# A change to a kernel

A Trainium2 kernel in raw Bass. Each change is traced through the code before it is run; then its result is given, and at the end why.

## The inputs

From the reference program:

~~~python
D_MODEL = 1024
BATCH = 1
SEQ = 512
DEPTH = 2
HEAD_DIM = 64
N_HEADS_MIX = D_MODEL // HEAD_DIM
H_MOBA = N_HEADS_MIX // 4
H_NSA = N_HEADS_MIX // 2
H_SB = N_HEADS_MIX - H_MOBA - H_NSA
D_MIX = N_HEADS_MIX * HEAD_DIM
ROT_DIM = HEAD_DIM // 4
ROPE_THETA = 500000.0
Q_BLOCK = 128
MOBA_BLOCK = 256
MOBA_TOPK = 3
NSA_KV_HEADS = 2
NSA_GROUP = H_NSA // NSA_KV_HEADS
NSA_CMP_LEN = 32
NSA_CMP_STRIDE = 16
NSA_CMP_HIDDEN = 256
NSA_SLC_BLOCK = 64
NSA_SLC_TOPN = 16
NSA_WINDOW = 512
NSA_FORCE_SCORE = 1e4
MEM_TOKENS = 256
X_HEADS = 4
X_HEAD_DIM = D_MODEL // X_HEADS
D_FF = 2816
CONV_WIDTH = 3
MAX_POS_OFFSET = 4096
EPS = 1e-6
NEG = -1e30
PROJ_SIZES = (H_MOBA * HEAD_DIM,) * 3 + (H_NSA * HEAD_DIM,) + (NSA_KV_HEADS * HEAD_DIM,) * 6 + (3 * H_NSA,) + (H_SB * HEAD_DIM,) * 3
D_PROJ = sum(PROJ_SIZES)
kernel_name = 'hybrid_moba_nsa_stickbreaking_block'
~~~

The reference program's inputs, by name, type and shape:

~~~text
x: float32 [1, 512, 1024]
mem: float32 [1, 256, 1024]
positions: int32 [1, 512]
norm_mix_pre: float32 [2, 1024]
norm_mix_post: float32 [2, 1024]
w_in: float32 [2, 1024, 2840]
w_out: float32 [2, 1024, 1024]
cmp_pe_k: float32 [2, 32, 64]
cmp_pe_v: float32 [2, 32, 64]
cmp_wk1: float32 [2, 2048, 256]
cmp_wk2: float32 [2, 256, 64]
cmp_wv1: float32 [2, 2048, 256]
cmp_wv2: float32 [2, 256, 64]
norm_x_pre: float32 [2, 1024]
norm_x_post: float32 [2, 1024]
norm_mem: float32 [2, 1024]
x_wq: float32 [2, 1024, 1024]
x_wk: float32 [2, 1024, 1024]
x_wv: float32 [2, 1024, 1024]
x_wo: float32 [2, 1024, 1024]
norm_ffn_pre: float32 [2, 1024]
norm_ffn_post: float32 [2, 1024]
ffn_w_up: float32 [2, 1024, 5632]
ffn_conv_w: float32 [2, 3, 2816]
ffn_conv_b: float32 [2, 2816]
ffn_w_down: float32 [2, 2816, 1024]
~~~

## The kernel

This version passes the check below. Parts that the changes do not touch are left out, as marked.

~~~python
import numpy as np
import concourse.bass as bass
from concourse import mybir
from contextlib import ExitStack
F32 = mybir.dt.float32
F32R = mybir.dt.float32r
I32 = mybir.dt.int32
ACT = mybir.ActivationFunctionType
ALU = mybir.AluOpType
AX = mybir.AxisListType
P = 128
D = 1024
S = 512
T = S // P
KD = D // P
DEPTH = 2
HD = 64
# ... lines 18 to 23 left out
NCMP = 31
CMPP = 32
MQ, MK, MV = 0, 256, 512
NQ, NKC, NVC, NKS, NVS, NKW, NVW = 768, 1280, 1408, 1536, 1664, 1792, 1920
NG, SQ, SK, SV = 2048, 2072, 2328, 2584
RING = 2
UW = 2048
U_IN, U_CMP, U_OUT, U_XK, U_XV, U_XQ, U_XO, U_UP, U_DOWN = 0, 12, 16, 20, 24, 28, 32, 36, 58
# ... lines 32 to 55 stand in the diff
    return vec[l].unsqueeze(0).broadcast_to([P, vec.shape[1]])
class Signal:
    def __init__(self, sem, per_layer, start=0):
        self.sem, self.per_layer, self.start, self.seen = sem, per_layer, start, 0
    def at(self, l, n):
        return l * self.per_layer + (n + self.start)
def build(nc, x, mem, positions, norm_mix_pre, norm_mix_post, w_in, w_out, cmp_pe_k, cmp_pe_v,
# ... lines 63 to 66 left out
    with ctx:
        place = [(nc.sbuf_base + 63) // 64 * 64]
        def region(nbytes):
            at = place[0]
            place[0] += (nbytes + 31) // 32 * 32
            assert place[0] <= nc.sbuf_usable_end, place
            return at
        def view(name, shape, dt, offset):
            return nc.alloc_sbuf_tensor_at(name, shape, dt, offset=offset)
        def new(name, shape, dt=F32):
            return view(name, shape, dt, region(int(np.prod(shape[1:])) * 4))
        raw = new("raw", [P, RING, UW])
        w_hi = new("w_hi", [P, RING, UW], F32R)
        w_lo = new("w_lo", [P, RING, UW], F32R)
        h = new("h", [P, T, D])
        X = region(2 * KD * S * 4)
        a_hi = view("a_hi", [P, KD, S], F32R, X)
# ... lines 84 to 89 stand in the diff
        m_lo = view("m_lo", [P, KD, MEM], F32R, Y + 8192)
        xqT = view("xqT", [P, KD, S], F32, Y + 16384)
        xkT = view("xkT", [P, KD, MEM], F32, Y + 32768)
        gain_row = view("gain_row", [P, D], F32, Y + 40960)
        gT = view("gT", [P, NF, S], F32, Y)
        R = region(T * D * 4)
        rows = view("rows", [P, T, D], F32, R)
        oT = view("oT", [P, KD, S], F32, R)
        rope_tmp = view("rope_tmp", [P, 4, T * 64], F32, R)
        twice = view("twice", [P, T, 4, 2, HD], F32, R + 4096)
        xb = view("xb", [P, 16 * 62], F32, R)
        xb_hi = view("xb_hi", [P, 16 * 62], F32R, R + 3968)
# ... lines 102 to 108 stand in the diff
        vec_a, vec_b = vec_rows[:, 0, :], vec_rows[:, 1, :]
        M = region(2 * D * 4)
# ... lines 111 to 119 stand in the diff
        xprob = view("xprob", [P, 2, MEM], F32, W)
        xprobT = view("xprobT", [P, 2, 2, S], F32, W + 4096)
        conv = view("conv", [P, 3, S], F32, W)
        gel = view("gel", [P, 3, S], F32, W + 3 * S * 4)
        stage = view("stage", [P, 5, P], F32, W)
        ident = new("ident", [P, P])
        ident_r = new("ident_r", [P, P], F32R)
        causal = new("causal", [P, P], F32R)
        strictT = new("strictT", [P, P], F32R)
        strict_mul = new("strict_mul", [P, P])
        neg_tri = new("neg_tri", [P, P])
        neg_ones = new("neg_ones", [P, P])
        cmp_mask = new("cmp_mask", [P, T, CMPP], F32R)
        cmp_valid = new("cmp_valid", [P, T])
        vecs = new("vecs", [P, 152])
        sums = new("sums", [P, 40])
        est = new("est", [P, 40])
        rstd = new("rstd", [P, 40])
        nt = new("nt", [P, 2])
        eps_t = new("eps_t", [P, 1])
# ... lines 140 to 146 stand in the diff
        rden = new("rden", [P, 8])
        pos_i = view("pos_i", [P, 5], I32, R)
        pos_f = view("pos_f", [P, 5], F32, R + 32)
        ang = view("ang", [P, 2, 40], F32, R + 64)
        turns = view("turns", [P, 2, 40], F32, R + 64 + 320)
        banks = ctx.enter_context(nc.psum_tensor("banks", [P, 8 * 512], F32))
        def bank(b, n=512, at=0, rows_=P):
            return banks[0:rows_, b * 512 + at:b * 512 + at + n]
        signals = {}
        def signal(name, per_layer, start=0):
            s = Signal(ctx.enter_context(nc.semaphore(name)), per_layer, start)
            signals[name] = s
            return s
# ... lines 160 to 164 left out
        dve_chain, act_chain = plain("dve_chain"), plain("act_chain")
# ... lines 166 to 184 left out
        mT_psum = signal("mT_psum", KD)
        mT_hi = signal("mT_hi", KD)
        mT_lo = signal("mT_lo", KD)
# ... lines 188 to 198 left out
        cgT_ready = signal("cgT_ready", 2)
        cmp2_psum = signal("cmp2_psum", 2)
        kc_roped = signal("kc_roped", 1)
        vc_ready = signal("vc_ready", 1)
        kcT_psum = signal("kcT_psum", 1)
        kcT_ready = signal("kcT_ready", 1)
# ... lines 205 to 207 left out
        sb_log = signal("sb_log", 4)
        sb_prob = signal("sb_prob", 4)
        sb_pv = signal("sb_pv", 2)
        qk = signal("qk", NI)
        maxed = signal("maxed", NI)
# ... lines 213 to 220 stand in the diff
        o_lo = signal("o_lo", 4)
        out_psum = signal("out_psum", 9)
        xk_ready = signal("xk_ready", 4)
        xv_psum = signal("xv_psum", 3)
        xv_ready = signal("xv_ready", 4)
# ... lines 226 to 243 left out
        def inc(ins, s):
            made[id(s)] = made.get(id(s), 0) + 1
            return ins.then_inc(s.sem, 1)
        def unit_source(l, u):
            if u < U_CMP:
                c, kh = divmod(u, 2)
# ... lines 250 to 280 left out
        def wait_unit(eng, l, u):
            eng.wait_ge(unit_used.sem, unit_used.at(l, u + 1))
        def wait_proj(eng, l, c, t):
            if t < 3:
                eng.wait_ge(proj_psum.sem, proj_psum.at(l, 3 * c + t + 1))
            else:
                wait_unit(eng, l, U_IN + 2 * c + 1)
        def wait_out(eng, l, post, t):
            if t < 3:
                eng.wait_ge(out_psum.sem, out_psum.at(l, 3 * post + t + 1))
            else:
                wait_unit(eng, l, (U_XK, U_UP, UNITS)[post] - 1)
        def wait_xv(eng, l, b):
            if b < 3:
                eng.wait_ge(xv_psum.sem, xv_psum.at(l, b + 1))
            else:
                wait_unit(eng, l, U_XQ - 1)
        def wait_cols(eng, l, done, n, u, m):
            if m == 0:
                eng.wait_ge(done.sem, done.at(l, n + 1))
            else:
                wait_unit(eng, l, u)
        def proj_parts(c, t):
            b = c % 2 * 4 + t
            pairs = proj[:, t, NQ:NQ + 512].rearrange("p (m g d) -> p g m d", g=2, d=HD)
            if c == 1:
                return [(bank(b, 256), proj[:, t, MV:MV + 256]),
                        (bank(b, 256, 256).rearrange("p (m d) -> p m d", d=HD), pairs[:, 0])]
            if c == 2:
                return [(bank(b, 256).rearrange("p (m d) -> p m d", d=HD), pairs[:, 1]),
# ... lines 311 to 334 stand in the diff
            sp.dma_start(h[:], x[0].rearrange("(t p) d -> p t d", p=P)).then_inc(pro_x, 16)
            with sp.Fori(0, DEPTH) as l:
                for u in range(UNITS):
                    sp.wait_ge(lo_made.sem, l * UNITS + (u + 1))
                    sp.dma_start(unit_view(raw, u), unit_source(l, u)).then_inc(raw_landed[u % RING], 16)
# ... lines 340 to 343 left out
        def _(pool):
            def link(ins, n):
                ins.then_inc(pro_pool, 1)
                pool.wait_ge(pro_pool, n)
            link(pool.memset(stage[:, 0:4, :], 0.0), 1)
            pool.memset(vec_rows[:], 0.0).then_inc(pro_pool, 1)
            pool.memset(ident[:], 0.0).then_inc(pro_pool, 1)
# ... lines 351 to 353 left out
            pool.memset(kcT[:], 0.0).then_inc(pro_pool, 1)
            link(pool.memset(cmp_valid[:], 1.0), 8)
            pool.affine_select(out=ident[:], in_=ident[:], compare_op=ALU.not_equal, fill=1.0, base=0,
# ... lines 357 to 361 left out
            pool.affine_select(out=stage[:, 3, :].rearrange("p (t j) -> p t j", t=T),
                               in_=stage[:, 3, :].rearrange("p (t j) -> p t j", t=T),
                               compare_op=ALU.is_ge, fill=NEG, base=-31,
                               pattern=[[P, T], [-16, CMPP]], channel_multiplier=1).then_inc(pro_pool, 1)
# ... lines 366 to 371 left out
            pool.tensor_copy(ident_r[:], ident[:]).then_inc(pro_pool, 1)
            pool.tensor_copy(causal[:], stage[:, 1, :]).then_inc(pro_pool, 1)
            pool.tensor_copy(strictT[:], stage[:, 2, :]).then_inc(pro_pool, 1)
            pool.tensor_copy(cmp_mask[:].rearrange("p t j -> p (t j)"), stage[:, 3, :]).then_inc(pro_pool, 1)
# ... lines 376 to 378 left out
            pool.memset(den[:], 0.0).then_inc(pro_const, 1)
# ... lines 380 to 386 left out
        def _(act):
            count = [0]
            def link(ins):
                count[0] += 1
                ins.then_inc(act_chain, 1)
                act.wait_ge(act_chain, count[0])
# ... lines 393 to 398 left out
            act.dma_start(pos_i[0:NCMP, 4:5],
                          positions[:, 16:S].rearrange("b (j c) -> (b j) c", c=16)[:, 15:16], allow_slow_non_contiguous=True).then_inc(pro_pos, 16)
# ... lines 401 to 407 left out
            with act.Fori(0, DEPTH) as l:
# ... lines 409 to 417 left out
                def hi_parts(inst, gain):
                    for k in range(KD):
                        act.wait_ge(aT_psum.sem, aT_psum.at(l, KD * inst + k + 1))
                        scale = vecs[:, gain + k:gain + k + 1] if gain is not None else 1.0
# ... lines 422 to 433 left out
                for vec in (norm_mix_pre, norm_x_pre, norm_mem, norm_ffn_pre):
                    act.dma_start(vec_a[g:g + 8, :], vec[l].rearrange("(k p) -> k p", p=P)).then_inc(vecs_landed.sem, 16)
                    g += 8
                for vec in (cmp_pe_k, cmp_pe_v):
                    act.dma_start(vec_a[g:g + 16, :], vec[l].rearrange("(q a) d -> q (a d)", a=2)).then_inc(vecs_landed.sem, 16)
# ... lines 439 to 450 left out
                for c in range(6):
                    cast_to(2 * c + 3)
                    for t in (0, 1):
                        wait_proj(act, l, c, t)
                        for src, dst in proj_parts(c, t):
                            ins = act.activation(dst, src, ACT.Copy)
# ... lines 457 to 460 left out
                inc(act.activation(gates[:], proj[:, :, NG:NG + 24], ACT.Exp, scale=-1.0), gated)
                act.wait_ge(blk_psum.sem, blk_psum.at(l, 4))
                for i, w in enumerate((cmp_wk2, cmp_wv2)):
                    act.dma_start(w2[:, i], w[l].rearrange("(c p) n -> p c n", p=P)).then_inc(w2_landed.sem, 16)
                for b in range(4, 18, 2):
                    act.wait_ge(blk_psum.sem, blk_psum.at(l, b + 1))
                    i = b - 4
                    dst = qT[:, i, :] if i < 8 else kT[:, i - 8, :]
                    inc(act.activation(dst, bank(blk_bank(b)), ACT.Copy, scale=HD ** -0.5 if i < 8 else 1.0), blk_act)
                for i in range(2):
                    cast_to(U_CMP + 2 * i + 3)
                    wait_unit(act, l, U_CMP + 2 * i + 1)
# ... lines 473 to 494 stand in the diff
                    link(act.activation(tmp, src, ACT.Abs))
                    link(act.activation(tmp, tmp, ACT.Exp, scale=-1.0))
                    inc(act.activation(tmp, tmp, ACT.Ln, bias=1.0), sb_l)
                def sb_exp(hh):
                    act.wait_ge(sb_log.sem, sb_log.at(l, hh + 1))
                    inc(act.activation(sb_tmp[:, hh, :], banks[:, 1536 * (hh % 2):1536 * (hh % 2) + SB_ALL], ACT.Exp), sb_prob)
                sb_softplus(0)
                sb_softplus(1)
                sb_exp(0)
                sb_softplus(2)
# ... lines 505 to 513 stand in the diff
                act.dma_start(gain_row[:], row_broadcast(norm_mix_post, l)).then_inc(gain_landed[0].sem, 16)
                for k in range(KD):
                    act.wait_ge(mT_psum.sem, mT_psum.at(l, k // 2 * 2 + 2))
                    inc(act.activation(m_hi[:, k, :], bank(k // 2, MEM, k % 2 * MEM), ACT.Copy,
                                       scale=vecs[:, 16 + k:17 + k]), mT_hi)
# ... lines 519 to 522 left out
                act.dma_start(gain_row[:], row_broadcast(norm_x_post, l)).then_inc(gain_landed[1].sem, 16)
                cast_to(U_XO + 2)
                def copy_xT(i):
# ... lines 526 to 528 left out
                    inc(act.activation(xprobT[:, i // 4 % 2, :, P * (i % 4):P * (i % 4) + P],
                                       bank(2 + i % 2, MEM).rearrange("p (m q) -> p m q", m=2), ACT.Copy), xpT_ready)
                def hi_o(j):
                    act.wait_ge(xo_psum.sem, xo_psum.at(l, j + 1))
                    inc(act.activation(a_hi[:, j, :], bank(4 + j % 4), ACT.Copy), xo_hi)
                for i in range(16):
# ... lines 535 to 537 left out
                    inc(act.activation(xprob[:, i % 2, :], bank(i % 2, MEM), ACT.Exp,
                                       bias=neg_max[:, i % 8:i % 8 + 1], accum_out=den[:, i % 8:i % 8 + 1]), xexped)
# ... lines 540 to 548 left out
                act.dma_start(gain_row_ffn[:], row_broadcast(norm_ffn_post, l)).then_inc(gain_landed[2].sem, 16)
# ... lines 550 to 552 left out
                for f in range(NF):
# ... lines 554 to 557 left out
                    inc(act.activation(gel[:, f % 3, :], conv[:, f % 3, :], ACT.Gelu_apprx_tanh,
                                       bias=vecs[:, 130 + f:131 + f]), gelued)
# ... lines 560 to 570 left out
        def _(dve):
            count = [0]
            def link(ins):
                count[0] += 1
                ins.then_inc(dve_chain, 1)
                dve.wait_ge(dve_chain, count[0])
# ... lines 577 to 613 left out
            dve.sem_clear(dve_chain)
            count[0] = 0
            dve.memset(sums[:], 0.0).then_inc(h_done.sem, 1)
            with dve.Fori(0, DEPTH) as l:
# ... lines 618 to 624 left out
                def lo_parts(inst, gain):
                    for k in range(KD):
                        dve.wait_ge(aT_hi.sem, aT_hi.at(l, KD * inst + k + 1))
# ... lines 628 to 633 left out
                def post_and_pre(post, pre, gain):
                    dve.wait_ge(gain_landed[post].sem, gain_landed[post].at(l, 16))
                    for t in range(T + 1):
                        if t < T:
# ... lines 638 to 640 left out
                            link(dve.scalar_tensor_tensor(rows[:, t, :], banks[:, 1024 * t:1024 * t + 1024], rstd[:, c:c + 1],
                                                          gain[:], ALU.mult, ALU.mult))
                            inc(dve.tensor_tensor(h[:, t, :], h[:, t, :], rows[:, t, :], ALU.add), h_done)
                        if pre is not None and t:
# ... lines 645 to 648 left out
                for t in range(2):
                    dve.wait_ge(mem_est.sem, mem_est.at(l, t + 1))
                    newton(32 + t)
                    inc(dve.tensor_scalar(mem_rows[:, t, :], mem_rows[:, t, :], rstd[:, 32 + t:33 + t], None, ALU.mult), mem_normed)
                def rope_heads(col, n, table_heads):
                    dve.wait_ge(proj_act.sem, proj_act.at(l, 2 * ((col + 64 * n - 1) // 512) + 2))
                    dst = proj[:, :, col:col + 64 * n].rearrange("p t (m d) -> p t m d", d=HD)
                    shape = [P, T, n, 8]
                    cs = cos_t[:, 0:4, :].unsqueeze(2).broadcast_to(shape)
                    sn = sin_t[:, 0:4, :].unsqueeze(2).broadcast_to(shape)
                    tmp = [rope_tmp[:, i, 0:T * n * 8].rearrange("p (t m d) -> p t m d", t=T, d=8) for i in range(4)]
                    inc(rope(dst, cs, sn, tmp), roped)
                    dve.wait_ge(roped.sem, roped.at(l, table_heads))
                for c in range(6):
                    for t in (2, 3):
                        wait_proj(dve, l, c, t)
                        for src, dst in proj_parts(c, t):
                            ins = dve.tensor_copy(dst, src)
# ... lines 667 to 670 left out
                    if c == 2:
                        rope_heads(NQ, 8, 2)
                    if c == 3:
                        rope_heads(NKS, 2, 3)
                        rope_heads(NKW, 2, 4)
# ... lines 676 to 681 stand in the diff
                        wait_unit(dve, l, U_CMP + 1)
                    for g in range(2):
                        for a in range(2):
                            pp = slice(64 * a, 64 * a + 64)
                            src = banks[pp, 512 * (2 * i + g):512 * (2 * i + g) + 512].rearrange("p (j r) -> p r j", r=16)
                            dst = xb[pp, :].rearrange("p (q g j) -> p q g j", q=16, g=2)
                            for half in range(2):
                                q = slice(8 * half, 8 * half + 8)
                                pe = vecs[pp, 32 + 16 * i + 8 * half:40 + 16 * i + 8 * half].unsqueeze(2).broadcast_to([64, 8, NCMP])
                                ins = dve.tensor_tensor(dst[:, q, g, :], src[:, a:16:2, half:half + NCMP], pe, ALU.add)
                    link(ins)
                    link(dve.tensor_copy(xb_hi[:], xb[:]))
                    inc(dve.tensor_tensor(xb_lo[:], xb[:], xb_hi[:].bitcast(F32), ALU.subtract), xb_ready)
                    if i == 0:
                        for b in range(5, 18, 2):
                            dve.wait_ge(blk_psum.sem, blk_psum.at(l, b + 1))
                            j = b - 4
                            if j < 8:
                                inc(dve.tensor_scalar(qT[:, j, :], bank(blk_bank(b)), HD ** -0.5, None, ALU.mult), blk_dve)
                            else:
                                inc(dve.tensor_copy(kT[:, j - 8, :], bank(blk_bank(b))), blk_dve)
                def compressed(step):
                    i, part = divmod(step, 2)
                    if part == 0:
                        dve.wait_ge(cgT_psum.sem, cgT_psum.at(l, i + 1))
# ... lines 707 to 747 stand in the diff
                    dve.wait_ge(sb_l.sem, sb_l.at(l, hh + 1))
                    if hh >= 2:
                        dve.wait_ge(sb_log.sem, sb_log.at(l, hh - 1))
                    sp = sb_sp[:, hh % 2, :]
                    link(dve.scalar_tensor_tensor(sp, banks[:, 1536 * (hh % 2):1536 * (hh % 2) + SB_ALL], 0.0,
                                                  sb_tmp[:, hh, :], ALU.max, ALU.add))
                    for k in range(T):
                        s = slice(SB_OFF[k], SB_OFF[k] + P)
                        ins = dve.tensor_tensor(sp[:, s], sp[:, s], strict_mul[:], ALU.mult)
                    inc(ins, sb_masked)
                for j in range(4):
                    dve.wait_ge(o_hi.sem, o_hi.at(l, j + 1))
                    inc(dve.tensor_tensor(a_lo[:, 2 * j:2 * j + 2, :], oT[:, 2 * j:2 * j + 2, :],
                                          a_hi[:, 2 * j:2 * j + 2, :].bitcast(F32), ALU.subtract), o_lo)
                for k in range(KD):
                    dve.wait_ge(mT_hi.sem, mT_hi.at(l, k // 2 * 2 + 2))
                    inc(dve.scalar_tensor_tensor(m_lo[:, k, :], bank(k // 2, MEM, k % 2 * MEM), vecs[:, 16 + k:17 + k],
                                                 m_hi[:, k, :].bitcast(F32), ALU.mult, ALU.subtract), mT_lo)
# ... lines 766 to 773 left out
                for m in range(KD):
                    wait_cols(dve, l, xq_psum, m // 2, U_XQ + m // 2, m % 2)
                    inc(dve.tensor_scalar(xqT[:, m, :], bank(m % 4), 256 ** -0.5, None, ALU.mult), xq_ready)
                def xscale(i):
                    dve.wait_ge(xexped.sem, xexped.at(l, i + 1))
                    r = rden[:, i % 8:i % 8 + 1]
                    link(dve.reciprocal(r, den[:, i % 8:i % 8 + 1]))
# ... lines 781 to 802 left out
                for f in range(NF + 1):
                    if f < NF:
                        jp, b = divmod(f, 2)
                        src = banks[:, 512 * (jp % 2 * 4 + b):512 * (jp % 2 * 4 + b) + 512]
# ... lines 807 to 822 left out
                dve.sem_clear(dve_chain)
                count[0] = 0
        @block.tensor
        def _(pe):
# ... lines 827 to 831 left out
            with pe.Fori(0, DEPTH) as l:
# ... lines 833 to 835 left out
                def transpose_rows(inst):
                    for k in range(KD):
                        if k >= 4:
                            pe.wait_ge(aT_lo.sem, aT_lo.at(l, KD * inst + k - 3))
# ... lines 840 to 866 left out
                for c in range(6):
                    for kh in range(2):
                        u = U_IN + 2 * c + kh
                        hi, lo = unit(u)
                        for t in range(T):
                            if c >= 2 and kh == 0:
                                done = proj_act if t < 2 else proj_dve
                                pe.wait_ge(done.sem, done.at(l, 2 * (c - 2) + t % 2 + 1))
                            for k in range(4):
                                if c == 0 and t == 0 or c == 1 and kh == 0 and t == 0 and k == 0:
                                    pe.wait_ge(aT_lo.sem, aT_lo.at(l, 4 * kh + k + 1 if c == 0 else KD))
# ... lines 878 to 889 left out
                for b, col in enumerate([None] * 4 + pairs_q + pairs_k + [NKS, NKW]):
                    if b == 8:
                        pe.wait_ge(xb_ready.sem, xb_ready.at(l, 1))
                    if b >= 10:
                        done = blk_act if b % 2 == 0 else blk_dve
                        pe.wait_ge(done.sem, done.at(l, (b - 10) // 2 + 1))
                    for t in range(T):
                        src = twice[:, t, b].rearrange("p a d -> p (a d)") if b < 4 else proj[:, t, col:col + P]
                        ins = pe.transpose(bank(blk_bank(b), P, P * t), src, ident[:])
# ... lines 899 to 901 left out
                for i in range(2):
                    pe.wait_ge(xb_ready.sem, xb_ready.at(l, i + 1))
                    for kh in range(2):
                        u = U_CMP + 2 * i + kh
                        hi, lo = unit(u)
                        for k in range(8):
                            q = 8 * kh + k
                            st = slice(62 * q, 62 * q + 62)
# ... lines 910 to 912 left out
                def compressed(step):
                    i, part = divmod(step, 2)
                    if part == 0:
# ... lines 916 to 918 left out
                        for c in range(2):
                            ins = pe.transpose(bank(7, P, P * c), cg[:, i, P * c:P * c + P], ident[:])
                        inc(ins, cgT_psum)
                        if i:
                            inc(pe.transpose(bank(7, NCMP, 384), kc_rows[0:NCMP].rearrange("p g d -> p (g d)"), ident[0:NCMP, 0:NCMP]), kcT_psum)
                    else:
                        pe.wait_ge(w2_landed.sem, w2_landed.at(l, 32))
# ... lines 926 to 990 stand in the diff
                def sb_bank(hh, k, n, at=0):
                    c = 1536 * (hh % 2) + SB_OFF[k] + at
                    return banks[:, c:c + n]
                def sb_scores(hh):
                    b0, pair = 64 * (hh % 2), hh // 2
                    if hh >= 2:
                        pe.wait_ge(sb_prob.sem, sb_prob.at(l, hh - 1))
                    for k in range(T):
                        ins = pe.matmul(sb_bank(hh, k, SB_W[k]), kT[b0:b0 + HD, 2 + pair, P * k:P * k + P],
                                        qT[b0:b0 + HD, 6 + pair, P * k:S], start=k < 3, stop=True, skip_group_check=True)
                    inc(ins, sb_z)
                def sb_logs(hh):
                    sp = sb_sp[:, hh % 2, :]
                    pe.wait_ge(sb_masked.sem, sb_masked.at(l, hh + 1))
                    for k in range(T):
                        pe.matmul(sb_bank(hh, k, P), ident_r[:], strictT[:], start=False, stop=False, skip_group_check=True)
                        ins = pe.matmul(sb_bank(hh, k, SB_W[k]), neg_tri[:], sp[:, SB_OFF[k]:SB_OFF[k] + SB_W[k]],
                                        start=False, stop=False, skip_group_check=True)
                        for j in range(k + 1, T):
                            ins = pe.matmul(sb_bank(hh, k, SB_W[j], P * (j - k)), neg_ones[:], sp[:, SB_OFF[j]:SB_OFF[j] + SB_W[j]],
                                            start=False, stop=False, skip_group_check=True)
                    inc(ins, sb_log)
                def sb_values(m):
                    pe.wait_ge(sb_prob.sem, sb_prob.at(l, 2 * m + 2))
                    for k in range(T):
                        for hp in range(2):
                            hh = 2 * m + hp
                            ins = pe.matmul(bank(6 + m, S - P * k, P * k)[HD * hp:HD * hp + HD], proj[:, k, SV + HD * hh:SV + HD * hh + HD],
                                            sb_tmp[:, hh, SB_OFF[k]:SB_OFF[k] + SB_W[k]], start=k == 0, stop=k == T - 1)
                    inc(ins, sb_pv)
# ... lines 1021 to 1035 left out
                pe.wait_ge(mT_lo.sem, mT_lo.at(l, KD))
                pe.wait_ge(oT_done.sem, oT_done.at(l, 8))
# ... lines 1038 to 1075 left out
                def xscores(i):
                    head, t = divmod(i, 4)
# ... lines 1078 to 1090 left out
                def xvalues(head):
                    pe.wait_ge(xpT_ready.sem, xpT_ready.at(l, 4 * head + 4))
# ... lines 1093 to 1140 left out
~~~

## The check

Each version is built for the chip and then run in the instruction-level simulator with its race detector on. The run must end, and the outputs must be finite and agree with the reference within bounds. A version can fail by a data race, a semaphore race, a deadlock, NaN or inf, wrong values, a read of memory that it has not written, or a refusal by the build. The simulator fills memory that was never written with NaN and refuses most reads of bytes that still belong to an earlier tile.

## Change 1, to the kernel above

~~~diff
--- before.py
+++ after.py
@@ -32,24 +32,27 @@
 UNITS = 70
 assert UNITS % RING == 0
 IN_W = [512] * 5 + [280]
-GROUPS = [(m, "moba") for m in range(2)] + [(m, k) for m in range(2, 6) for k in ("cmp", "sel", "win")]
-GI = 2 * T
-NI = GI * len(GROUPS)
-LAG_T, LAG_COPY, LAG_PV = 3, 4, 12
+GROUPS = [(m, "moba") for m in range(2)] + [(m, k) for m in range(2, 6) for k in ("sel", "cmp", "win")]
+ITEMS = [(g, t, hp) for g, (_, kind) in enumerate(GROUPS)
+         for t in range(1 if kind == "cmp" else T) for hp in range(1 if kind == "cmp" else 2)]
+NI = len(ITEMS)
+LAST = [max(i for i in range(NI) if ITEMS[i][0] == g) for g in range(len(GROUPS))]
+LAG_SCALE, LAG_T, LAG_COPY, LAG_V = 2, 3, 4, 6
+PIECES = sorted((LAST[g] + LAG_V + (6 if kind == "cmp" else 2 * k), g, k)
+                for g, (_, kind) in enumerate(GROUPS) for k in range(1 if kind == "cmp" else T))
+STEPS = PIECES[-1][0] + 1
+PROBS = 5
 PT_STEP, PT_ALL = 512, 3 * 512 + P
 SB_OFF = [0, 512, 1024, 896]
 SB_W = [512, 384, 256, 128]
 SB_ALL = 1280
-def item(i):
-    g, r = divmod(i, GI)
-    return (*GROUPS[g], r // 2, r % 2)
+def full_groups(g):
+    return sum(kind != "cmp" for _, kind in GROUPS[:g])
 def item_keys(i):
-    _, kind, t, _ = item(i)
-    return CMPP if kind == "cmp" else P * (t + 1)
+    g, t, _ = ITEMS[i]
+    return 2 * T * CMPP if GROUPS[g][1] == "cmp" else P * (t + 1)
 def blk_bank(b):
     return b if b < 4 else (4, 5, 6, 7, 0, 1)[(b - 4) % 6]
-def row_broadcast(vec, l):
-    return vec[l].unsqueeze(0).broadcast_to([P, vec.shape[1]])
 def down_pieces(i):
     return [2 * i, 2 * i + 1] if i < 10 else [10 + i]
 def row_broadcast(vec, l):
@@ -84,6 +87,8 @@
         a_lo = view("a_lo", [P, KD, S], F32R, X + KD * S * 4)
         qT = view("qT", [P, 8, S], F32, X)
         kT = view("kT", [P, 6, S], F32, X + KD * S * 4)
+        cprobT = view("cprobT", [P, 2, 2, P], F32, X + (KD + 6) * S * 4)
+        vc_rows = view("vc_rows", [P, 2, HD], F32, X + (KD + 7) * S * 4)
         Y = region(T * NPROJ * 4)
         proj = view("proj", [P, T, NPROJ], F32, Y)
         m_hi = view("m_hi", [P, KD, MEM], F32R, Y)
@@ -102,7 +107,7 @@
         xb_lo = view("xb_lo", [P, 16 * 62], F32R, R + 7936)
         w2 = view("w2", [P, 2, 2, HD], F32, R + 11904)
         cg = view("cg", [P, 2, 256], F32, R + 12928)
-        cgT = view("cgT", [P, 2, 62], F32, R + 14976)
+        cgT = view("cgT", [P, 2, 2, T, CMPP], F32, R + 8192)
         kc_rows = view("kc_rows", [32, 2, HD], F32, R + 15488)
         rope_tmp2 = view("rope_tmp2", [32, 4, 16], F32, R + 16000)
         vec_rows = view("vec_rows", [P, 2, P], F32, R + 8192)
@@ -111,9 +116,9 @@
         mem_rows = view("mem_rows", [P, 2, D], F32, M)
         xv = view("xv", [P, 2, D], F32, M)
         gain_row_ffn = view("gain_row_ffn", [P, D], F32, M)
-        W = region(4 * PT_ALL * 4 + 4 * S * 4)
+        W = region(4 * PT_ALL * 4 + PROBS * S * 4)
         probT = view("probT", [P, 4, PT_ALL], F32, W)
-        prob = view("prob", [P, 4, S], F32, W + 4 * PT_ALL * 4)
+        prob = view("prob", [P, PROBS, S], F32, W + 4 * PT_ALL * 4)
         sb_sp = view("sb_sp", [P, 2, SB_ALL], F32, W)
         sb_tmp = view("sb_tmp", [P, 4, SB_ALL], F32, W + 2 * SB_ALL * 4)
         squares = view("squares", [P, D], F32, W)
@@ -140,7 +145,9 @@
         cos_t = new("cos_t", [P, 5, 8])
         sin_t = new("sin_t", [P, 5, 8])
         kcT = new("kcT", [P, CMPP])
-        vc_rows = new("vc_rows", [32, 2, HD])
+        cmp_gates = new("cmp_gates", [P, T, 8])
+        c_max = new("c_max", [P, 2, T])
+        c_den = new("c_den", [P, 2, T])
         gates = new("gates", [P, T, 24])
         neg_max = new("neg_max", [P, 8])
         den = new("den", [P, 8])
@@ -213,8 +220,7 @@
         exped = signal("exped", NI)
         scaled = signal("scaled", NI)
         pT_psum = signal("pT_psum", NI)
-        pT_act = signal("pT_act", NI // 2)
-        pT_dve = signal("pT_dve", NI // 2)
+        pT_copied = signal("pT_copied", NI)
         pv = signal("pv", len(GROUPS))
         oT_done = signal("oT_done", 8)
         o_hi = signal("o_hi", 4)
@@ -311,24 +317,12 @@
                         (bank(b, 256, 256).rearrange("p (m d) -> p m d", d=HD).unsqueeze(2).broadcast_to([P, 4, 2, HD]),
                          twice[:, t])]
             return [(bank(b, IN_W[c]), proj[:, t, 512 * c:512 * c + IN_W[c]])]
-        CMP_STEPS = [3, 6, 9, 12]
-        def copy_T(eng, l, i, done):
-            _, kind, t, hp = item(i)
-            g = i // GI
-            eng.wait_ge(pT_psum.sem, pT_psum.at(l, i + 1))
-            if g >= 2:
-                eng.wait_ge(pv.sem, pv.at(l, g - 1))
-            buf = probT[:, 2 * (g % 2) + hp, :]
-            if kind == "cmp":
-                src, dst = bank(3 + i % 3, P, 0, CMPP), buf[0:CMPP, P * t:P * t + P]
-            else:
-                src = bank(3 + i % 3, P * (t + 1)).rearrange("p (k q) -> p k q", q=P)
-                dst = buf[:, P * t:P * t + 384 * t + P].rearrange("p (k q) -> p k q", q=P)[:, 0:3 * t + 1:3, :] if t else \
-                    buf[:, 0:P].rearrange("p (k q) -> p k q", q=P)
-            if done is pT_act:
-                inc(eng.activation(dst, src, ACT.Copy), done)
-            else:
-                inc(eng.tensor_copy(dst, src), done)
+        CMP_STEPS = [3, 7, 11, 15]
+        def pt_bank(i):
+            return 3 + i % 3
+        def probs(i):
+            p = prob[:, i % PROBS, 0:item_keys(i)]
+            return p.rearrange("p (h t j) -> p h t j", h=2, j=CMPP) if GROUPS[ITEMS[i][0]][1] == "cmp" else p
         block = ctx.enter_context(nc.Block())
         @block.sync
         def _(sp):
@@ -473,22 +467,43 @@
                     inc(act.activation(cg[0:62, i, :], bank(4 + i, 256, 0, 62), ACT.Gelu_apprx_tanh), cmp_gelu)
                 cast_to(U_OUT + 2)
                 act.preload_act_table_set("natural_log_exp_and_others")
-                def copy_o(m, b, done, n):
+                def copy_o(m, done, n):
                     act.wait_ge(done.sem, done.at(l, n))
-                    inc(act.activation(oT[:, m, :], bank(b), ACT.Copy), oT_done)
-                for i in range(NI + LAG_PV):
+                    inc(act.activation(oT[:, m, :], bank(6 + m % 2), ACT.Copy), oT_done)
+                def exponentials(i):
+                    act.wait_ge(maxed.sem, maxed.at(l, i + 1))
+                    if i >= PROBS:
+                        act.wait_ge(pT_psum.sem, pT_psum.at(l, i - PROBS + 1))
+                    if GROUPS[ITEMS[i][0]][1] == "cmp":
+                        inc(act.activation(probs(i), probs(i), ACT.Exp), exped)
+                    else:
+                        inc(act.activation(probs(i), bank(i % 3, item_keys(i)), ACT.Exp,
+                                           bias=neg_max[:, i % 8:i % 8 + 1], accum_out=den[:, i % 8:i % 8 + 1]), exped)
+                def copy_T(i):
+                    g, t, hp = ITEMS[i]
+                    kind = GROUPS[g][1]
+                    act.wait_ge(pT_psum.sem, pT_psum.at(l, i + 1))
+                    if kind == "cmp":
+                        if g >= 6:
+                            act.wait_ge(pv.sem, pv.at(l, g - 5))
+                        src, dst = bank(pt_bank(i), 2 * P).rearrange("p (h q) -> p h q", h=2), cprobT[:, g // 3 % 2]
+                    else:
+                        turn = full_groups(g)
+                        if turn >= 2:
+                            last = max(j for j in range(g) if full_groups(j) == turn - 2 and GROUPS[j][1] != "cmp")
+                            act.wait_ge(pv.sem, pv.at(l, last + 1))
+                        buf = probT[:, 2 * (turn % 2) + hp, :]
+                        src = bank(pt_bank(i), P * (t + 1)).rearrange("p (k q) -> p k q", q=P)
+                        dst = buf[:, P * t:P * t + 384 * t + P].rearrange("p (k q) -> p k q", q=P)[:, 0:3 * t + 1:3 if t else 1, :]
+                    inc(act.activation(dst, src, ACT.Copy), pT_copied)
+                for i in range(STEPS + 1):
                     if i < NI:
-                        n = item_keys(i)
-                        act.wait_ge(maxed.sem, maxed.at(l, i + 1))
-                        if i >= 4:
-                            act.wait_ge(pT_psum.sem, pT_psum.at(l, i - 3))
-                        inc(act.activation(prob[:, i % 4, 0:n], bank(i % 3, n), ACT.Exp,
-                                           bias=neg_max[:, i % 8:i % 8 + 1], accum_out=den[:, i % 8:i % 8 + 1]), exped)
-                    if 0 <= i - LAG_COPY < NI and (i - LAG_COPY) % 2 == 0:
-                        copy_T(act, l, i - LAG_COPY, pT_act)
-                    g, r = divmod(i - LAG_PV, GI)
-                    if r == 1 and g >= 0 and (g == len(GROUPS) - 1 or GROUPS[g][0] != GROUPS[g + 1][0]):
-                        copy_o(GROUPS[g][0], 6 + GROUPS[g][0] % 2, pv, g + 1)
+                        exponentials(i)
+                    if 0 <= i - LAG_COPY < NI:
+                        copy_T(i - LAG_COPY)
+                    for step, g, k in PIECES:
+                        if step == i - 1 and k == T - 1 and GROUPS[g][1] in ("moba", "win"):
+                            copy_o(GROUPS[g][0], pv, g + 1)
                 def sb_softplus(hh):
                     src, tmp = banks[:, 1536 * (hh % 2):1536 * (hh % 2) + SB_ALL], sb_tmp[:, hh, :]
                     act.wait_ge(sb_z.sem, sb_z.at(l, hh + 1))
@@ -505,9 +520,9 @@
                 sb_exp(1)
                 sb_softplus(3)
                 sb_exp(2)
-                copy_o(6, 6, sb_pv, 1)
+                copy_o(6, sb_pv, 1)
                 sb_exp(3)
-                copy_o(7, 7, sb_pv, 2)
+                copy_o(7, sb_pv, 2)
                 act.wait_ge(oT_done.sem, oT_done.at(l, 8))
                 for j in range(4):
                     inc(act.activation(a_hi[:, 2 * j:2 * j + 2, :], oT[:, 2 * j:2 * j + 2, :], ACT.Copy), o_hi)
@@ -676,6 +691,8 @@
                 dve.wait_ge(gated.sem, gated.at(l, 1))
                 link(dve.tensor_scalar(gates[:], gates[:], 1.0, None, ALU.add))
                 link(dve.reciprocal(gates[:], gates[:]))
+                link(dve.tensor_tensor(cmp_gates[:], gates[:].rearrange("p t (h c) -> p t h c", c=3)[:, :, :, 0],
+                                       cmp_valid[:].unsqueeze(2).broadcast_to([P, T, 8]), ALU.mult))
                 for i in range(2):
                     dve.wait_ge(blk_psum.sem, blk_psum.at(l, 4))
                     if i:
@@ -707,41 +724,64 @@
                         if i:
                             dve.wait_ge(kcT_psum.sem, kcT_psum.at(l, 1))
                             inc(dve.tensor_copy(kcT[:, 0:NCMP], bank(7, NCMP, 384)), kcT_ready)
-                        inc(dve.tensor_copy(cgT[:], bank(7, 256).rearrange("p (c j) -> p c j", c=2)[:, :, 0:62]), cgT_ready)
+                        src = bank(7, 256).rearrange("p (c j) -> p c j", c=2)[:, :, 0:62].rearrange("p c (g j) -> p c g j", g=2)
+                        for c in range(2):
+                            ins = dve.tensor_copy(cgT[:, c, :, :, 0:NCMP], src[:, c].unsqueeze(2).broadcast_to([P, 2, T, NCMP]))
+                        inc(ins, cgT_ready)
                     else:
                         dve.wait_ge(cmp2_psum.sem, cmp2_psum.at(l, i + 1))
-                        src = bank(7, 128, 256, NCMP).rearrange("p (g d) -> p g d", g=2)
+                        src = bank(7, 128, 256).rearrange("p (g d) -> p g d", g=2)
                         if i == 0:
-                            link(dve.tensor_copy(kc_rows[0:NCMP], src))
+                            link(dve.tensor_copy(kc_rows[0:NCMP], src[0:NCMP]))
                             shape = [NCMP, 2, 8]
                             cs = cos_t[0:NCMP, 4:5, :].broadcast_to(shape)
                             sn = sin_t[0:NCMP, 4:5, :].broadcast_to(shape)
                             tmp = [rope_tmp2[0:NCMP, j, :].rearrange("p (g d) -> p g d", g=2) for j in range(4)]
                             inc(rope(kc_rows[0:NCMP], cs, sn, tmp), kc_roped)
                         else:
-                            inc(dve.tensor_copy(vc_rows[0:NCMP], src), vc_ready)
-                def scale(i):
-                    m, kind, t, hp = item(i)
-                    n = item_keys(i)
+                            inc(dve.tensor_copy(vc_rows[:], src), vc_ready)
+                def row_max(i):
+                    dve.wait_ge(qk.sem, qk.at(l, i + 1))
+                    if GROUPS[ITEMS[i][0]][1] == "cmp":
+                        src = bank(i % 3, item_keys(i)).rearrange("p (h t j) -> p h t j", h=2, j=CMPP)
+                        if i >= PROBS:
+                            dve.wait_ge(pT_psum.sem, pT_psum.at(l, i - PROBS + 1))
+                        link(dve.tensor_reduce(c_max[:], src, AX.X, ALU.max))
+                        inc(dve.tensor_tensor(probs(i), src, c_max[:].unsqueeze(3).broadcast_to([P, 2, T, CMPP]), ALU.subtract), maxed)
+                    else:
+                        inc(dve.tensor_reduce(neg_max[:, i % 8:i % 8 + 1], bank(i % 3, item_keys(i)), AX.X, ALU.max, negate=True), maxed)
+                def row_sum(i):
+                    g = ITEMS[i][0]
+                    m, kind = GROUPS[g]
                     dve.wait_ge(exped.sem, exped.at(l, i + 1))
-                    link(dve.reciprocal(rden[:, i % 8:i % 8 + 1], den[:, i % 8:i % 8 + 1]))
-                    r = rden[:, i % 8:i % 8 + 1]
-                    if kind == "moba":
-                        ins = dve.tensor_scalar(prob[:, i % 4, 0:n], prob[:, i % 4, 0:n], r, None, ALU.mult)
+                    if kind == "cmp":
+                        link(dve.tensor_reduce(c_den[:], probs(i), AX.X, ALU.add))
+                        link(dve.reciprocal(c_den[:], c_den[:]))
+                        ins = dve.tensor_tensor(c_den[:], c_den[:], cmp_gates[:, :, 2 * m - 4:2 * m - 2].rearrange("p t h -> p h t"), ALU.mult)
                     else:
-                        c = 3 * (2 * m + hp - 4) + ("cmp", "sel", "win").index(kind)
-                        if kind == "cmp":
-                            link(dve.tensor_tensor(r, r, cmp_valid[:, t:t + 1], ALU.mult))
-                        ins = dve.tensor_scalar(prob[:, i % 4, 0:n], prob[:, i % 4, 0:n], r, gates[:, t, c:c + 1], ALU.mult, ALU.mult)
+                        ins = dve.reciprocal(rden[:, i % 8:i % 8 + 1], den[:, i % 8:i % 8 + 1])
+                    count[0] += 1
+                    ins.then_inc(dve_chain, 1)
+                def scale(i, sum_made):
+                    g, t, hp = ITEMS[i]
+                    m, kind = GROUPS[g]
+                    dve.wait_ge(dve_chain, sum_made)
+                    if kind == "cmp":
+                        ins = dve.tensor_tensor(probs(i), probs(i), c_den[:].unsqueeze(3).broadcast_to([P, 2, T, CMPP]), ALU.mult)
+                    elif kind == "moba":
+                        ins = dve.tensor_scalar(probs(i), probs(i), rden[:, i % 8:i % 8 + 1], None, ALU.mult)
+                    else:
+                        c = 3 * (2 * m + hp - 4) + (1 if kind == "sel" else 2)
+                        ins = dve.tensor_scalar(probs(i), probs(i), rden[:, i % 8:i % 8 + 1], gates[:, t, c:c + 1], ALU.mult, ALU.mult)
                     inc(ins, scaled)
-                for i in range(NI + LAG_COPY):
+                for i in range(NI + LAG_SCALE):
+                    if i >= LAG_SCALE:
+                        row_sum(i - LAG_SCALE)
+                        sum_made = count[0]
                     if i < NI:
-                        dve.wait_ge(qk.sem, qk.at(l, i + 1))
-                        inc(dve.tensor_reduce(neg_max[:, i % 8:i % 8 + 1], bank(i % 3, item_keys(i)), AX.X, ALU.max, negate=True), maxed)
-                    if 1 <= i <= NI:
-                        scale(i - 1)
-                    if i >= LAG_COPY and (i - LAG_COPY) % 2:
-                        copy_T(dve, l, i - LAG_COPY, pT_dve)
+                        row_max(i)
+                    if i >= LAG_SCALE:
+                        scale(i - LAG_SCALE, sum_made)
                     if i in CMP_STEPS:
                         compressed(CMP_STEPS.index(i))
                 for hh in range(4):
@@ -926,65 +966,70 @@
                         pe.wait_ge(cgT_ready.sem, cgT_ready.at(l, i + 1))
                         for g in range(2):
                             for c in range(2):
-                                ins = pe.matmul(bank(7, HD, 256 + HD * g, NCMP), cgT[:, c, NCMP * g:NCMP * g + NCMP], w2[:, i, c, :],
+                                ins = pe.matmul(bank(7, HD, 256 + HD * g), cgT[:, c, g].rearrange("p n j -> p (n j)"), w2[:, i, c, :],
                                                 start=c == 0, stop=c == 1)
                         inc(ins, cmp2_psum)
+                def query(m, kind, hp):
+                    head = 2 * m + hp
+                    return (HD * hp, m) if kind == "moba" else (HD * ((head - 4) // 4), 2 + (head - 4) % 4)
                 def scores(i):
-                    m, kind, t, hp = item(i)
-                    head = 2 * m + hp
-                    g = (head - 4) // 4
-                    b0, pair = (HD * hp, m) if kind == "moba" else (HD * g, 2 + (head - 4) % 4)
+                    g, t, hp = ITEMS[i]
+                    m, kind = GROUPS[g]
                     n = item_keys(i)
                     if i >= 3:
                         pe.wait_ge(exped.sem, exped.at(l, i - 2))
-                    if kind == "cmp" and GROUPS.index((m, kind)) == 2 and t == 0 and hp == 0:
-                        pe.wait_ge(kcT_ready.sem, kcT_ready.at(l, 1))
-                    keys = {"moba": kT[b0:b0 + HD, m % 2, 0:n], "sel": kT[b0:b0 + HD, 4, 0:n],
-                            "win": kT[b0:b0 + HD, 5, 0:n], "cmp": kcT[b0:b0 + HD, :]}[kind]
-                    pe.matmul(bank(i % 3, n), qT[b0:b0 + HD, pair, P * t:P * t + P], keys, start=True, stop=False)
                     if kind == "cmp":
-                        inc(pe.matmul(bank(i % 3, CMPP), ident_r[:], cmp_mask[:, t, :], start=False, stop=True), qk)
+                        if g == GROUPS.index((2, "cmp")):
+                            pe.wait_ge(kcT_ready.sem, kcT_ready.at(l, 1))
+                        for hp in range(2):
+                            pe.matmul(bank(i % 3, P, P * hp), ident_r[:], cmp_mask[:].rearrange("p t j -> p (t j)"),
+                                      start=True, stop=False, skip_group_check=True)
+                            b0, pair = query(m, kind, hp)
+                            for t in range(T):
+                                ins = pe.matmul(bank(i % 3, CMPP, P * hp + CMPP * t), qT[b0:b0 + HD, pair, P * t:P * t + P],
+                                                kcT[b0:b0 + HD, :], start=False, stop=True, skip_group_check=True)
+                        inc(ins, qk)
                     else:
+                        b0, pair = query(m, kind, hp)
+                        keys = kT[b0:b0 + HD, {"moba": m, "sel": 4, "win": 5}[kind], 0:n]
+                        pe.matmul(bank(i % 3, n), qT[b0:b0 + HD, pair, P * t:P * t + P], keys, start=True, stop=False)
                         inc(pe.matmul(bank(i % 3, P, n - P), ident_r[:], causal[:], start=False, stop=True), qk)
                 def transposes(i):
-                    _, kind, t, _ = item(i)
                     pe.wait_ge(scaled.sem, scaled.at(l, i + 1))
                     if i >= 3:
-                        j = i - 3
-                        done = pT_dve if j % 2 else pT_act
-                        pe.wait_ge(done.sem, done.at(l, j // 2 + 1))
-                    if kind == "cmp":
-                        ins = pe.transpose(bank(3 + i % 3, P, 0, CMPP), prob[:, i % 4, 0:CMPP], ident[:])
-                    else:
-                        for k in range(t + 1):
-                            ins = pe.transpose(bank(3 + i % 3, P, P * k), prob[:, i % 4, P * k:P * k + P], ident[:])
+                        pe.wait_ge(pT_copied.sem, pT_copied.at(l, i - 2))
+                    for k in range(item_keys(i) // P):
+                        ins = pe.transpose(bank(pt_bank(i), P, P * k), prob[:, i % PROBS, P * k:P * k + P], ident[:])
                     inc(ins, pT_psum)
-                def values(g):
+                def values(g, k):
                     m, kind = GROUPS[g]
-                    for done in (pT_act, pT_dve):
-                        pe.wait_ge(done.sem, done.at(l, T * (g + 1)))
-                    first = kind in ("moba", "cmp")
-                    if first and m >= 2:
-                        pe.wait_ge(oT_done.sem, oT_done.at(l, m - 1))
-                    for k in range(1 if kind == "cmp" else T):
-                        for hp in range(2):
-                            head = 2 * m + hp
-                            kg = (head - 4) // 4
-                            dst = bank(6 + m % 2, S - P * k, P * k)[HD * hp:HD * hp + HD]
-                            if kind == "cmp":
-                                ins = pe.matmul(dst, vc_rows[0:NCMP, kg, :], probT[0:NCMP, 2 * (g % 2) + hp, 0:S], start=True, stop=False)
-                            else:
-                                col = {"moba": MV + HD * head, "sel": NVS + HD * kg, "win": NVW + HD * kg}[kind]
-                                ins = pe.matmul(dst, proj[:, k, col:col + HD], probT[:, 2 * (g % 2) + hp, PT_STEP * k:PT_STEP * k + S - P * k],
-                                                start=first and k == 0, stop=kind in ("moba", "win") and k == T - 1)
-                    inc(ins, pv)
-                for i in range(NI + LAG_PV):
+                    if k == 0:
+                        pe.wait_ge(pT_copied.sem, pT_copied.at(l, LAST[g] + 1))
+                        if kind in ("moba", "sel") and m >= 2:
+                            pe.wait_ge(oT_done.sem, oT_done.at(l, m - 1))
+                    for hp in range(2):
+                        kg = (2 * m + hp - 4) // 4
+                        half = slice(HD * hp, HD * hp + HD)
+                        if kind == "cmp":
+                            for t in range(T):
+                                pp = slice(CMPP * t, CMPP * t + NCMP)
+                                ins = pe.matmul(bank(6 + m % 2, P, P * t)[half], vc_rows[pp, kg, :], cprobT[pp, g // 3 % 2, hp, :],
+                                                start=False, stop=False)
+                        else:
+                            col = {"moba": MV + HD * (2 * m + hp), "sel": NVS + HD * kg, "win": NVW + HD * kg}[kind]
+                            ins = pe.matmul(bank(6 + m % 2, S - P * k, P * k)[half], proj[:, k, col:col + HD],
+                                            probT[:, 2 * (full_groups(g) % 2) + hp, PT_STEP * k:PT_STEP * k + S - P * k],
+                                            start=kind != "win" and k == 0, stop=kind != "sel" and k == T - 1)
+                    if kind == "cmp" or k == T - 1:
+                        inc(ins, pv)
+                for i in range(STEPS):
                     if i < NI:
                         scores(i)
                     if LAG_T <= i < NI + LAG_T:
                         transposes(i - LAG_T)
-                    if i >= LAG_PV and (i - LAG_PV) % GI == 0:
-                        values((i - LAG_PV) // GI)
+                    for step, g, k in PIECES:
+                        if step == i:
+                            values(g, k)
                     if i in CMP_STEPS:
                         compressed(CMP_STEPS.index(i))
                 pe.wait_ge(oT_done.sem, oT_done.at(l, 6))
~~~

### Trace

1. Hunks in order.
 - Constants: ITEMS, LAST, PIECES, PROBS=5, new lags; a duplicate `row_broadcast` goes.
 - Views: `cprobT` and `vc_rows` move into X, `cgT` goes to R+8192 as [P,2,2,T,CMPP], W grows by 2048 bytes, `prob` has 5 slots. New `cmp_gates`, `c_max`, `c_den`.
 - Signals: `pT_act`/`pT_dve` become `pT_copied`.
 - ACT: all exponentials and transposed copies, `copy_o` keyed on PIECES.
 - DVE: `cmp_gates`, replicated `cgT`, `row_max`, `row_sum`, delayed `scale`.
 - PE: cmp scores as one item, 128-row compressed output, values in pieces, cmp values per t.

2. Counts. Two moba groups give items 0..15. Each m=2..5 gives 8+1+8=17, so NI=84 in 14 groups. LAST = 7,15,23,24,32,40,41,49,57,58,66,74,75,83. PIECES: g0 at 13,15,17,19; g1 at 21..27; g2 at 29..35; g3 at 36; g4 at 38..44; g5 at 46..52; g6 at 53; g13 at 89..95. STEPS=96. `pv` gets one increment per group, 14. The item signals each get 84. The sel, cmp, win order holds.

3. Space. With NPROJ taken as SV+256=2840 (its line is left out): raw, w_hi, w_lo 49152; h 16384; X 32768; Y 45440; R 16384; M 8192; W 26624+10240=36864, giving 205184. Small tiles: seven squares 3584, cmp_mask 512, cmp_valid 32, vecs 608, three of 160, nt and eps 64, cos/sin 320, kcT 128, cmp_gates 128, c_max/c_den 64, gates 384, three of 32. Sum 211584, against 212992 if usable space is 208 KiB. It fits by 1408 bytes less the base, which is not printed. Some risk remains.

4. Are the X aliases safe? kT ends at X+14·2048=28672; cprobT holds 2048 bytes to 30720; vc_rows takes 512 more. Both lie in old a_lo, whose projection matmuls precede the compressed ones in PE order. Later a_lo writes wait on `o_hi`, which follows `oT_done` 8. No overlap in time.

5. Does `cgT` read unwritten bytes? Only j<31 is written, while `"p n j -> p (n j)"` reads j=31 too. R+8192..10240 lies inside xb_lo (R+7936..11904), fully written with finite values. The stray columns give PSUM rows 31,63,95,127, copied to vc_rows and skipped by `CMPP * t + NCMP`. DVE overwrites xb_lo through `cgT` only after `cgT_psum`, a PE increment behind all xb_lo matmuls. The second cgT write waits for cgT_psum 2, behind the first reads. Closed, finite.

6. Bank 7. Compressed step 3 is read by DVE at loop 15. values(1,0) at PE step 21 waits `pT_copied` 16, reached through scaled 16 at DVE loop 17, later than that read. This also orders vc_rows before step 36.

7. Slots. prob slot i%5: exponentials(5) waits pT_psum 1, item 0 transposed. For cmp item 24, DVE itself waits pT_psum 20, item 19, before its subtract. scores(i) waits exped i-2, so item i-3 has left bank i%3; the cmp exp reads SBUF, but it follows `maxed`, after both DVE reads. pt banks: transposes(3) waits pT_copied 1. neg_max/den use eight slots, while scaling lags by two.

8. probT turns. g=2: turn 2, last=0, pv 1 at PE step 19, copy at ACT step 20. g=4: turn 3, last=1, pv 2 at step 27, copy at ACT 29. g=5: turn 4, last=2, pv 3 at step 35, copy at 37. g=7: turn 5, last=4, pv 5 at 44, copy at 46. cprobT slot g//3%2 is 1,0,1,0; g=9 waits pv 4 (g=3), g=12 waits pv 7 (g=6). `copy_o(0)` runs at ACT step 20; sel of m=2 waits oT_done 1 at step 29.

9. Could the queues lock? PE step s needs exped s-2, scaled s-2 (DVE loop s-1) and pT_copied s-5 (ACT step s-2). DVE loop s needs qk s+1, issued first in PE step s. ACT step s needs pT_psum s-3, from PE step s-1. Everything looks back or to the opening of the same step. The cmp stages at 3,7,11,15 agree on PE and DVE. No cycle.

10. Chain waits. `row_sum` increments without waiting; `sum_made` is taken before row_max and waited before scale. A cmp row_max increments beyond it and waits for the higher count. The producers of c_den are linked. No stale scalar.

11. cmp score values. The mask matmul starts each hp region; hp 1's start clears bits only after hp 0's four products are done. Both hp use the same b0, since `(head - 4) // 4` is equal for 2m and 2m+1. Column 31 is masked (511-31-496<0). A fully masked row gives exp(0), denominator 32 and gate 0. The transposed rows are (t,j), which matches `pp`. Arithmetic is right.

12. cmp values: is anything unordered inside PE? For t=0..3, `vc_rows[pp, kg, :]` and `cprobT[pp, ...]` start at partitions 0, 32, 64, 96 with 31 rows, so the four matmuls sit in four disjoint row tiles. All write `bank(6 + m % 2, P, P * t)[half]`: one bank, the same two quadrants, columns 0, 128, 256, 384. The Trainium skill's PSUM page says different row tiles cannot access one bank at the same time and software must order them; measured, such writes raise PSUM_COLLISION even though matmuls issue in order. Its TensorE page gives about 4 ns between starts of matmuls in different row tiles, so they overlap for nearly their whole length.

13. Does any line close step 12? Between t and t+1 there is only `ins = pe.matmul(...)`; no increment and no PE wait appears until `inc(ins, pv)`. Disjoint columns do not help, since the rule is per bank × quadrant. The old code used only `vc_rows[0:NCMP]`, one row tile, followed by full 128-row matmuls. The K=64 scores beside the K=128 mask share rows; scores of the other half reuse a bank only after `exped`. The new loop is the only printed place with disjoint row tiles in one bank.

14. Weighing. Slots, waits, coverage and values hold; the space total is close but appears to fit. The fault standing is the four row-tiled cmp matmuls into bank 6 or 7 with nothing between them, first at PE step 36. The expected outcome is a PSUM bank conflict report; the uncertainty is whether the detector models row tiles within PE. If it does not, a pass is likely.

Verdict before the run: it fails with a data race (chance of passing: 46 in 100).

### Result

The version read memory that it had not written, or went out of bounds.

~~~text
RuntimeError: Attempt to read data for sbuf tensor cgT_75 (id: 32) accessed memory that's potentially conflicting with
  - xb_lo_72 (line 78, 
~~~

## Trying a fix

The message, cut inside its list, refuses a read of `cgT_75` because bytes it covers are still recorded as belonging to `xb_lo_72`. `cgT` occupies R+8192 to R+10240, inside `xb_lo` at R+7936 to R+11904. The two copies fill only `0:NCMP`, columns 0 to 30 of each 32. The changed matmul operand `cgT[:, c, g].rearrange("p n j -> p (n j)")` also reads column 31, last written as `xb_lo`. Step 5 saw that read but wrongly accepted it because the old values are finite. A repair can write column 31 through `cgT` in every layer, after the wait on `cgT_psum` that follows the reads of `xb_lo`, and before `cgT_ready`. Clearing there keeps the 128-row output. `vc_rows`, `cprobT` and the compressed `prob` items are written over all they read.

~~~diff
--- before.py
+++ after.py
@@ -725,4 +725,6 @@
                             dve.wait_ge(kcT_psum.sem, kcT_psum.at(l, 1))
                             inc(dve.tensor_copy(kcT[:, 0:NCMP], bank(7, NCMP, 384)), kcT_ready)
+                        if i == 0:
+                            link(dve.memset(cgT[:].rearrange("p c g t j -> p (c g t j)"), 0.0))
                         src = bank(7, 256).rearrange("p (c j) -> p c j", c=2)[:, :, 0:62].rearrange("p c (g j) -> p c g j", g=2)
                         for c in range(2):
~~~

The memset claims all 2048 bytes per partition of `cgT`, and `link` orders the copies behind it. The second compressed stage leaves the zero columns intact, and the next layer clears them again. The extra chain count comes outside the span between `sum_made` and its wait, and no space is added. The main risk is a fault hidden until now, above all the four row-tiled compressed matmuls of step 12. A pass is somewhat more likely than not. Chance of passing: 70 in 100.

The patched version failed with a data race.

~~~text
PsumBankConflict: PSUM bank conflict (core 0): PE WRITE(banks) and the earlier PE WRITE(banks) both use PSUM bank 6, partitions 0-31, and nothing orders them: the earlier instruction is PE instruction #981 and engine PE is only synchronized with PE instructions through #971. PSUM collision: two Tensor Engine matmuls from different row tiles (stationary operands at SBUF partitions 0 and 32, tiling mode 32x64) write the same PSUM bank quadrant (partitions 0-63 and 0-63) without ordering. The PE array runs different row tiles of one tiling mode concurrently; on trn2 this is NRT error 1004 (PSUM_COLLISION) at 4 or more fp32 columns per matmul and silently wrong sums at 1-2 columns. Order the two with a semaphore wait, or put them on different banks. (neuron-cc's scheduler fences such pairs, in a pass concourse does not run; Tile serializes the accesses to each PSUM bank.)
[cut]
~~~

### A second try, on top of the first

The first fault is gone: the run no longer refuses `cgT`, and another fault, which it hid, now shows. The message, cut at its end, reports two PE writes to bank 6, partitions 0-31. Their stationary operands start at partitions 0 and 32, in mode 32x64. The earlier write is #981, while PE is synchronized only through #971. These are t=0 and t=1 of the loop over `vc_rows[pp, kg, :]`: `pp` moves by `CMPP`, but every `[half]` output stays in one bank. Step 12 found this. The repair can make each matmul wait for completion of the preceding row tile. Separate banks would need more accumulation space and additions. A new signal is needed because `pv` counts whole groups. Its seven increments per group leave the final matmul for `pv`. No other printed loop changes row tile within one bank and one tiling mode unguarded.

~~~diff
--- before.py
+++ after.py
@@ -222,4 +222,5 @@
         pT_psum = signal("pT_psum", NI)
         pT_copied = signal("pT_copied", NI)
+        row_tile_done = signal("row_tile_done", 4 * (2 * T - 1))
         pv = signal("pv", len(GROUPS))
         oT_done = signal("oT_done", 8)
@@ -1018,4 +1019,8 @@
                                 ins = pe.matmul(bank(6 + m % 2, P, P * t)[half], vc_rows[pp, kg, :], cprobT[pp, g // 3 % 2, hp, :],
                                                 start=False, stop=False)
+                                n = T * hp + t + 1
+                                if n < 2 * T:
+                                    inc(ins, row_tile_done)
+                                    pe.wait_ge(row_tile_done.sem, row_tile_done.at(l, (2 * T - 1) * (m - 2) + n))
                         else:
                             col = {"moba": MV + HD * (2 * m + hp), "sel": NVS + HD * kg, "win": NVW + HD * kg}[kind]
~~~

Each of the first seven matmuls in a compressed group increments the signal and PE waits for it, so no two row tiles can write one bank together. Four groups give 28 increments per layer, matching the declared count. The last matmul carries only `pv`. Each wait follows its own increment, so no cycle arises. Replacing two old signals by `pT_copied` leaves room for one semaphore. Remaining risks are the switch to the 128-row window matmuls and faults not yet reached. Chance of passing: 82 in 100.

The patched version passed the check.

The run confirms both patches against this check; no chip ran the version. The faults are cured: the padding is written, and each row tile waits for its predecessor. The wait at n = 4 is more order than the rule asks, since `hp` 0 and 1 write different quadrants. The first try places its memset behind the matmuls that read `xb_lo`; those matmuls stand in left-out lines (910 to 912), so that order rests on the passing run and not on printed code. The second patch passed only with the first in place, and no run tested it alone.

## Why change 1 failed

The first rule is the check's own: most reads of bytes that still belong to an earlier tile are refused, finite or not. Before the change `cgT` was [P, 2, 62] at R+14976, clear of `xb_lo`, which ends at R+11904. Its copy wrote all 62 columns, and the matmul read 31 of them per head group.

In the failing version this read alone would not harm a chip. Columns 31, 63, 95 and 127 reach only the output rows of those numbers, which `src[0:NCMP]` drops in the first compressed stage and `CMPP * t + NCMP` excludes in the second. For this fault only the checker objects.

The second rule is of the chip, from the Trainium skill's PSUM page: matmuls of different row tiles of one tiling mode must be ordered before they write one bank and quadrant, whatever their columns. Queue order is not enough. Before the change each head had one compressed matmul, with `vc_rows[0:NCMP]` in a single row tile, so no such pair existed.

The trace in hindsight. Step 5 ended "Closed, finite", as if finite contents and discarded rows sufficed. The check's text, with `0:NCMP` against the flattened 32-wide read, already decided for a refusal. Step 14 repeated the error when it said that coverage holds.

Step 14 let the fault of step 12 stand alone, and so called a pass likely if the detector did not model it. That was false: the padding is read at step 7, before the loop of step 12 is first reached at PE step 36, and its refusal does not depend on row tiles. Steps 12 and 13 were borne out once the padding was written: the next run reported the bank conflict. That run also settled the doubt of step 14, for the checker does model row tiles within PE. The patched version keeps the four row tiles and puts waits between them. Recounted, the space sum of step 3 and the PIECES of step 2 stand.

To carry over. When a change pads a view laid over an older one, compare the columns written under the new name with those each instruction reads; under this check, most reads of finite leftovers still fail even if their results are discarded. When it splits a matmul by partition slices, order the row tiles of one tiling mode that share a bank and quadrant.
